# A change to a kernel

A Trainium2 kernel in raw Bass. Each change is traced through the code before it is run; then its result is given, and at the end why.

## The inputs

From the reference program:

~~~python
D_MODEL = 1024
BATCH = 1
SEQ = 256
DEPTH = 4
N_MIXERS = 3
BLOCK = 128
ROPE_THETA = 10000.0
NORM_EPS = 1e-6
A_HEADS = 8
A_HEAD_DIM = D_MODEL // (2 * A_HEADS)
A_V_DIM = 2 * A_HEAD_DIM
A_IN = 4 * A_HEADS * A_HEAD_DIM + A_HEADS * A_V_DIM
B_HEADS = 16
B_HEAD_DIM = D_MODEL // B_HEADS
B_IN = 3 * B_HEADS * B_HEAD_DIM
C_HEADS = 16
C_KV_HEADS = 2
C_GROUP = C_HEADS // C_KV_HEADS
C_HEAD_DIM = 64
WINDOW = 128
C_IN = (C_HEADS + 2 * C_KV_HEADS) * C_HEAD_DIM
ROPE_DIM = 64
FFN_HIDDEN = -(-8 * D_MODEL // (3 * 256)) * 256
N_A = (DEPTH + 2) // 3
N_B = (DEPTH + 1) // 3
N_C = DEPTH // 3
DEPTH_2 = 1
PLE_DIM = 256
HEAD_DIM = 64
ATTN_WIDTH = D_MODEL // 2
ATTN_HEADS = ATTN_WIDTH // HEAD_DIM
SSM_WIDTH = D_MODEL - ATTN_WIDTH
SSM_GROUP = 16
SSM_GROUPS = SSM_WIDTH // SSM_GROUP
SSM_STATE = 64
MIX_WIDTH = ATTN_WIDTH + SSM_WIDTH
IN_WIDTH = 4 * ATTN_WIDTH + 2 * SSM_WIDTH
DILATED_CONFIGS = ((128, 1), (512, 4), (2048, 16))
BLOCK_Q = 128
EPS = 1e-6
DT_MIN = 1e-3
def setup_inputs(seed=0):
    out = dict(first_inputs(seed))
    for name, value in second_inputs(seed + 1).items():
        if name != "x":
            out[name + "_2"] = value
    return out
def setup_inputs(seed=0):
    import zlib
    import numpy as np
    out = dict(_drawn_inputs(seed))
    spreads = {}
    factors = {'c_sinks': 3.933,
     'mix_norm_2': 8.0,
     'q_norm_2': 8.0,
     'k_norm_2': 8.0,
     'lambda_re_2': 64.0,
     'lambda_im_2': 64.0,
     'log_dt_2': 64.0,
     'b_re_2': 64.0,
     'b_im_2': 64.0,
     'c_re_2': 64.0,
     'c_im_2': 64.0,
     'w_glu_2': 4.431,
     'b_glu_2': 64.0,
     'ple_norm_2': 64.0,
     'p_2': 2.914,
     'w_ple_gate_2': 4.347,
     'w_ple_proj_2': 2.92}
    for name, (base, spread) in spreads.items():
        noise = np.random.default_rng([zlib.crc32(name.encode()), seed]).standard_normal(out[name].shape)
        drawn = base * np.exp(spread * noise) if base else spread * noise
        out[name] = __import__('jax').numpy.asarray(drawn.astype(out[name].dtype))
    for name, factor in factors.items():
        out[name] = (out[name] * factor).astype(out[name].dtype)
    return out
~~~

## The kernel

This version passes the check below. Parts that the changes do not touch are left out, as marked.

~~~python
import math
from contextlib import ExitStack
import numpy as np
import concourse.bass as bass
from concourse import mybir
F32 = mybir.dt.float32
F32R = mybir.dt.float32r
I32 = mybir.dt.int32
ALU = mybir.AluOpType
ACT = mybir.ActivationFunctionType
AX = mybir.AxisListType.X
P = 128
TOK = 256
M = TOK // P
D = 1024
KT = D // P
HALF = 32
HD = 64
# ... lines 19 to 24 stand in the diff
SSM_COL = 512
CH = 16
TILES = 16
NEG = -2.0**100
EPS = 1e-6
# ... lines 30 to 35 left out
def constants():
# ... lines 37 to 45 left out
    parts = [
        ("ident", np.eye(P)),
# ... lines 48 to 104 left out
def weight_units():
    out = []
    for li, kind in enumerate(LAYERS):
        out += [(4 * li, k, kt) for ch in in_chunks(kind) for _, _, k, kt in ch]
        out += [(None, k, kt) for ch in out_chunks() for _, _, k, kt in ch]
        gate_up = [(4 * li + 2, k, 4) for k in (0, 4)]
        out += gate_up
        for _ in range(NCH - 1):
# ... lines 113 to 119 left out
def build(nc, a, out, layers=DEPTH):
    ctx = ExitStack()
    with ctx:
        def sb(name, shape, dt=F32):
            return ctx.enter_context(nc.sbuf_tensor(name, shape, dt))
        def sem(name):
            return ctx.enter_context(nc.semaphore(name))
        w_raw = sb("w_raw", [P, RING, UNIT])
        w_head = sb("w_head", [P, RING, UNIT], F32R)
        w_rest = sb("w_rest", [P, RING, UNIT], F32R)
        x = sb("x", [P, M, D])
        tok = sb("tok", [P, M, D])
# ... lines 132 to 138 stand in the diff
        scr_v = sb("scr_v", [P, 2, 512])
        scr_a = sb("scr_a", [P, D])
        qkv = sb("qkv", [P, M, 3072])
        q_t = sb("q_t", [P, 8, TOK])
        k_t = sb("k_t", [P, 8, TOK])
# ... lines 144 to 179 left out
        rstd_x = sb("rstd_x", [P, M])
# ... lines 181 to 198 left out
        def flat(t_, width):
            return t_.rearrange("p a b -> p (a b)")[:, 0:width]
        def four(t_):
            return t_.rearrange("p (i t) -> p i t", i=4)
        def tiles2(t_):
            return t_.rearrange("p (i t) -> p i t", i=2)
# ... lines 205 to 211 left out
        spare = [qkv[:, 1, D * i:D * i + D] for i in range(3)] + [q_t[:, 4:8, :].rearrange("p i t -> p (i t)")]
        tabs = [(spare[0], spare[1]), (spare[2], spare[3]), (flat(scr_v[:, :, :], D), flat(sc[:, :, :], D)), (flat(pr[:, :, :], D), flat(p_t[:, :, :], D))]
        u_t = k_t[:, 4:8, :]
        spent_const = CONSTS["neg_tri"][0]
        s5_area = [tiles2(t_) for t_ in (scr_a[:, 0:512], scr_a[:, 512:1024], gain[:, 0:512], gain[:, 512:1024], flat(gate_s[:, :, :], 512),
                                         flat(hid[:, :, :], 512), const[:, spent_const:spent_const + 512])]
# ... lines 218 to 223 left out
        p_tok = flat(pr[:, :, :], 1536)[:, D:1536].rearrange("p (m c) -> p m c", m=M)
        p_turned = flat(pr[:, :, :], 1536)[:, D:1536].rearrange("p (t c) -> p t c", t=2)
        d_pr = flat(mix[:, :, :], 768)
        d_spread = [flat(sc[:, :, :], 1536)[:, D:D + MAP], flat(p_t[:, :, :], 1536)[:, D:D + MAP]]
# ... lines 228 to 233 stand in the diff
        const_in = sem("const_in")
        ident_in = sem("ident_in")
        masks_in = sem("masks_in")
        masks_done = sem("masks_done")
# ... lines 238 to 244 left out
        rest_done = sem("rest_done")
        unit_used = sem("unit_used")
# ... lines 247 to 264 left out
        xt_head_done = sem("xt_head_done")
        xt_rest_done = sem("xt_rest_done")
        sq_done = sem("sq_done")
        v_step = sem("v_step")
        a_step = sem("a_step")
# ... lines 270 to 275 stand in the diff
        lam_exp = sem("lam_exp")
        lam_there = sem("lam_there")
        ang_done = sem("ang_done")
        trig_done = sem("trig_done")
        s_ready = sem("s_ready")
# ... lines 281 to 335 left out
        FFN_UNITS = 3 * NCH
# ... lines 337 to 348 left out
        def group(t_, g, by_half):
            return t_[:, 4 * (g % 2):4 * (g % 2) + 4, P * (g // 2):P * (g // 2) + P] if by_half else t_[:, 2 * g:2 * g + 2, :]
# ... lines 351 to 357 left out
        GLU_AT = ((4, 0), (5, 0), (7, 0), (7, TOK))
        def glu_bank(j):
            bank, at = GLU_AT[j]
            return ps[:, bank, at:at + TOK]
        def raw_unit(u):
            return FIRST_RAW <= u < FIRST_RAW + RAW_UNITS
        def half_tiles(g, half):
            return [tiles2(t_[:, 512 * half:512 * half + 512]) for t_ in tabs[g]]
# ... lines 366 to 368 left out
        def pieces(u):
            row, k0, kt = WEIGHTS[u]
            if row is None:
                return [(slice(1024 * h, 1024 * h + 1024), None, 2) for h in range(2)]
            n = UNIT // kt
            return [(slice(n * t, n * t + n), gain_t[:, k0 + t, row:row + 1], 1 if n == 512 else t % 2) for t in range(kt)]
        def acc_bank(kind, m, c):
            return {"diff": 2 + 2 * m + c, "stick": 2 + m + 2 * c, "window": C_ACC[m, c]}[kind]
        def closing(kind, u):
            if kind == "ffn":
# ... lines 379 to 386 left out
        def diff_turned(i):
            what, first = D_GROUPS[i]
            return (q_t if what == "q" else k_t)[:, first:first + 2, :]
# ... lines 390 to 393 left out
        def diff_o(t):
            bank, at = (t // 2, 256 * (t % 2)) if t < 4 else ((0, 256 * (t % 2)) if t < 6 else (1, 0) if t == 6 else (6, 0))
            return ps[:, bank, at:at + 256]
# ... lines 397 to 409 left out
        def win_turned(i):
            return k_t[:, 0:2, :] if i == 0 else q_t[:, 2 * i - 2:2 * i, :]
# ... lines 412 to 417 left out
        def cols_of(c):
            return slice(512 * c, 512 * c + 512)
# ... lines 420 to 430 left out
        def _(sp):
            first = CONSTS["inv_freq"][1]
            sp.dma_start(const[:, 0:first], a["constants"][:, 0:first]).then_inc(ident_in, 16)
            sp.dma_start(gain_rows, a["norm_gains"].rearrange("l r d -> (l r) d")).then_inc(gain_rows_in, 16)
            sp.dma_start(x[:, 0, :], a["x"][0, 0:P, :]).then_inc(x_in[0], 16)
            def load(u, more, dst1, src1, dst2, src2):
                if u == FIRST_GATE:
                    sp.wait_ge(tok_ready, TOK_PARTS)
                elif u == FIRST_GATE + RING:
                    sp.wait_ge(unit_used, FIRST_GATE - RING + 1)
                elif u >= RING and raw_unit(u - RING):
                    sp.wait_ge(unit_used, u - RING + 1)
                elif u >= RING:
                    sp.wait_ge(rest_done, quarters(u - RING) + 4 + more * 4)
                there = gate_raw_in if u == FIRST_GATE else raw_in[u % RING]
                sp.dma_start(dst1, src1).then_inc(there, 16)
                sp.dma_start(dst2, src2).then_inc(there, 16)
# ... lines 448 to 452 left out
            for li, kind in enumerate(layer_names):
                for w, chunks in ((w_in[kind][inst[li]], in_chunks(kind)), (w_out[kind][inst[li]], out_chunks())):
                    for chunk in chunks:
                        for c, n, k, kt in chunk:
                            load_cols(u, w, c, n, k, kt)
                            u += 1
                            if u == 1:
                                sp.dma_start(x[:, 1, :], a["x"][0, P:2 * P, :]).then_inc(x_in[1], 16)
                            if u == 3:
                                sp.dma_start(const[:, first:N_CONST], a["constants"][:, first:N_CONST]).then_inc(const_in, 16)
                                sp.dma_start(masks_raw, a["constants"][:, N_CONST:]).then_inc(masks_in, 16)
                gate, up, down = (kmaj(a[f"ffn_w_{n}"][li]) for n in ("gate", "up", "down"))
                def load_gu(u, more, k, col):
                    v = w_raw[:, u % RING, :].rearrange("p (t g n) -> p t g n", t=4, g=2)
                    load(u, more, v[:, :, 0, :], gate[:, k:k + 4, bass.ds(col, FCH)],
                         v[:, :, 1, :], up[:, k:k + 4, bass.ds(col, FCH)])
# ... lines 469 to 481 stand in the diff
            plan = [(w_in2, c) for j in L_ORDER for c in chunks[j]]
            first, second = out_chunks()
            plan += [(w_proj2, (0, D, 0, 2))] + [(w_out2, c) for c in first] + [(w_glu2, (0, 512, 0, 4))] + [(w_out2, c) for c in second]
            plan += [(w_gate2, c) for ch in col_units(D) for c in ch]
# ... lines 486 to 489 left out
            for i, (c, m, lo, hi, _) in enumerate(LAST_PARTS):
                w = slice(512 * c + lo, 512 * c + hi)
                sp.wait_ge(x_out, i + 1)
                sp.dma_start(out[0, P * m:P * m + P, w], x[:, m, w]).then_inc(out_done, 16)
            sp.wait_ge(out_done, 16 * len(LAST_PARTS))
# ... lines 495 to 500 left out
        def _(pool):
# ... lines 502 to 507 left out
            def powers():
                square_, both = s5[:, 0, :], s5[:, 1, :]
                pool.wait_ge(s5_par, 1)
                for j in range(7):
# ... lines 512 to 516 left out
                    step(pool.tensor_tensor(pow_c[:, j + 1, :], pow_c[:, j + 1, :], square_, ALU.subtract))
            def tables(g):
                cs, sn = (four(t_) for t_ in tabs[g])
                pool.memset(cs[:, :, 0:1], 1.0)
                step(pool.memset(sn[:, :, 0:1], 0.0))
                for j in range(8):
                    w = 1 << j
                    pc, pn = (t_[:, j, 4 * g:4 * g + 4].unsqueeze(2).to_broadcast([P, 4, w]) for t_ in (pow_c, pow_s))
                    c0, s0, c1, s1, t_ = cs[:, :, 0:w], sn[:, :, 0:w], cs[:, :, w:2 * w], sn[:, :, w:2 * w], tab_tmp[:, :, 0:w]
                    pool.tensor_tensor(c1, c0, pc, ALU.mult)
                    pool.tensor_tensor(s1, s0, pc, ALU.mult)
                    step(pool.tensor_tensor(t_, s0, pn, ALU.mult))
                    step(pool.tensor_tensor(c1, c1, t_, ALU.subtract))
                    step(pool.tensor_tensor(t_, c0, pn, ALU.mult))
                    last = pool.tensor_tensor(s1, s1, t_, ALU.add)
# ... lines 532 to 561 left out
            pool.tensor_copy(ident_r[:, :], C("ident"))
# ... lines 563 to 565 left out
            pool.tensor_tensor(share_rest[:, :], masks_raw[:, i_:i_ + MAP], masks_r[:, i_:i_ + MAP].bitcast(F32), ALU.subtract)
# ... lines 567 to 573 left out
            diffs = [li for li, kind in enumerate(LAYERS) if kind == "diff"]
            for i, li in enumerate(diffs):
                pool.tensor_scalar(subln[:, i, :], subln[:, i, :], 1.0 - (0.8 - 0.6 * math.exp(-0.3 * li)), None, ALU.mult)
            pool.wait_ge(lam_exp, 1)
            step(pool.tensor_tensor(lam_neg[:, :], lam_e[:, :, 1], lam_e[:, :, 0], ALU.subtract))
            for i, li in enumerate(diffs):
                last = pool.tensor_scalar(lam_neg[:, i:i + 1], lam_neg[:, i:i + 1], -(0.8 - 0.6 * math.exp(-0.3 * li)), None, ALU.add)
# ... lines 581 to 597 left out
            for li, kind in enumerate(layer_names):
                if kind == "diff":
                    rope_adds(4 * M * inst[li])
                if kind == "stick":
                    masks()
                for i in (2 * li, 2 * li + 1):
# ... lines 604 to 615 left out
        def _(act):
            n = dict(turn=0, xt=0, sq=0, bank=0, rstd=0, x=0, pair=0, o=0, oa=0, chain=0, ffn=0)
# ... lines 618 to 626 left out
            def head(u, more=0, between=None, some=(0, 4)):
                if isinstance(more, int) and more == 0 and u >= TOTAL:
# ... lines 629 to 633 left out
                else:
                    act.wait_ge(raw_in[s], 32 * (u // RING + (0 if u == FIRST_GATE + RING else 1)) + more * 32)
                if u == FIRST_GATE:
                    act.wait_ge(unit_used, u - 3 * RING + 1)
                elif u >= RING:
                    act.wait_ge(unit_used, u - RING + 1 + more * RING)
                for i, (w, by, count) in enumerate(quarters_of(u, some)[0]):
                    if between and i == 1:
                        between()
                    ins = act.activation(w_head[:, s, w], raw(u)[:, w], ACT.Copy, scale=1.0 if by is None else by)
                    if count:
                        ins.then_inc(head_done, count)
            def entry(by_half, split=None, norm=True, groups=range(4), there=None):
                for g in groups:
                    n["xt"] += 1
                    act.wait_ge(xt_ready, n["xt"])
                    act.activation(group(xt_head, g, by_half), group_bank(g, by_half), ACT.Copy).then_inc(xt_head_done, 1)
# ... lines 651 to 655 left out
            def gate_turned(i):
# ... lines 657 to 659 left out
                act.activation(group(xt_head, 2 * m + c, True), group_bank(i, True), ACT.Copy).then_inc(xt_head_done, 1)
# ... lines 661 to 667 left out
            def squares_of(some):
                for m, c, bank, ready in some:
                    act.wait_ge(*(ready if isinstance(ready, tuple) else (bank_ready, n["bank"] + ready)))
                    n["sq"] += 1
                    square(ps[:, bank, :], sq4[:, m, c:c + 1], (sq_done, n["sq"]))
            def s5_step_sizes():
                act.wait_ge(s5_in, 16)
                for half in range(2):
                    h_ = slice(64 * half, 64 * half + 64)
# ... lines 677 to 688 left out
            def window(u):
                def turned(i):
                    n["turn"] += 1
                    act.wait_ge(turn_ready, n["turn"])
                    act.activation(win_turned(i), ps[:, 6, :].rearrange("p (t c) -> p t c", t=2), ACT.Copy).then_inc(turn_used, 1)
                def spread_out(t):
# ... lines 695 to 697 left out
                    for c in range(2):
                        last = act.activation(win_p(t)[:, 384 * c:384 * c + 384], win_s(t)[:, c, 0:384], ACT.Copy)
# ... lines 700 to 704 left out
                def xt(g):
                    n["xt"] += 1
                    act.wait_ge(xt_ready, n["xt"])
                    act.activation(group(xt_head, g, False), win_xt(g), ACT.Copy).then_inc(xt_head_done, 1)
# ... lines 709 to 744 left out
            def close(kind, u, before_window=False):
                these, banks = closing(kind, u)
                squares_of(these[0:2])
                if kind == "ffn":
# ... lines 749 to 753 left out
                n["bank"] += banks
# ... lines 755 to 774 left out
            def diff(u, first):
                def chunk_out(j):
                    act.wait_ge(unit_used, u + 2 * j + 2)
                    act.wait_ge(rstd_done, n["rstd"])
                    for m in range(M):
                        last = act.activation(qkv[:, m, cols_of(D_ORDER[j])], ps[:, 2 * (j % 2) + m, :], ACT.Copy, scale=rstd_x[:, m:m + 1])
                    last.then_inc(evac_a, 1)
                def turned(i):
                    n["turn"] += 1
                    act.wait_ge(turn_ready, n["turn"])
                    act.activation(diff_turned(i), ps[:, diff_turn_bank(i), :].rearrange("p (t c) -> p t c", t=2), ACT.Copy).then_inc(turn_used, 1)
                def spread_out(t):
                    act.wait_ge(t_ready, n["pair"] + t + 1)
                    act.activation(spread(t), ps[:, 5, 0:384], ACT.Copy).then_inc(t_done, 1)
# ... lines 789 to 803 left out
                def xt(g):
                    n["xt"] += 1
                    act.wait_ge(xt_ready, n["xt"])
                    act.activation(group(xt_head, g, False), diff_xt(g), ACT.Copy).then_inc(xt_head_done, 1)
# ... lines 808 to 840 left out
            def stick(u):
                xt_before = n["xt"]
                def chunk_out(j):
                    act.wait_ge(unit_used, u + 2 * j + 2)
                    act.wait_ge(rstd_done, n["rstd"])
                    for m in range(M):
                        last = act.activation(qkv[:, m, cols_of(D_ORDER[j])], ps[:, 2 * (j % 2) + m, :], ACT.Copy, scale=rstd_x[:, m:m + 1])
                    last.then_inc(evac_a, 1)
                def turned(i):
                    n["turn"] += 1
                    act.wait_ge(turn_ready, n["turn"])
                    act.activation(diff_turned(i), ps[:, B_BANK[i], :].rearrange("p (t c) -> p t c", t=2), ACT.Copy).then_inc(turn_used, 1)
# ... lines 853 to 864 left out
                def xt(g):
                    n["xt"] += 1
                    act.wait_ge(xt_ready, n["xt"])
                    act.activation(group(xt_head, g, False), stick_xt(g), ACT.Copy).then_inc(xt_head_done, 1)
# ... lines 869 to 893 left out
            def ffn(u, before_window=False):
                f = n["ffn"] * NCH
                def silu(u, more=0, bank=0):
                    act.wait_ge(unit_used, u + more * 3)
                    if bank:
                        act.wait_ge(hid_done, f + 1)
# ... lines 900 to 929 stand in the diff
                u += FFN_UNITS
                return close("ffn", u, before_window)
            def s5_weights_there(i):
                dst = (b_t, c_t)[i // 2]
                for r_ in range(2):
                    act.wait_ge(wt_ready, i + r_ + 1)
                    act.activation(dst[:, r_, :, :].rearrange("p k c -> p (k c)"), ps[:, 2 + i + r_, :], ACT.Copy).then_inc(wt_done, 1)
            def dilated(u):
                def out_of(j, dst, func):
                    for m in range(M):
                        act.wait_ge(*((in_half, j + 1) if m == 0 else (unit_used, u + 2 * j + 2)))
                        act.activation(dst[:, m, :], ps[:, m, :], func, scale=rstd_x[:, m:m + 1]).then_inc(in_out, 1)
                def turned(dst, bank, by=1.0):
                    n["turn"] += 1
                    act.wait_ge(turn_ready, n["turn"])
                    act.activation(dst, ps[:, bank, :].rearrange("p (t c) -> p t c", t=2), ACT.Copy, scale=by).then_inc(turn_used, 1)
# ... lines 946 to 964 left out
                def spread_out(t):
# ... lines 966 to 968 left out
                    for c in range(2):
                        last = act.activation(d_spread[c], ps[:, 2 + c, 0:MAP], ACT.Copy)
                    last.then_inc(t_done, 1)
                def o_copied(g):
                    act.wait_ge(o_turned, g + 1)
                    act.activation(o_t[:, 2 * g:2 * g + 2, :], ps[:, 7, :].rearrange("p (t c) -> p t c", t=2), ACT.Copy).then_inc(o_there, 1)
                def proj_copied(m):
                    for j in range(2):
                        act.wait_ge(*((unit_used, u + PROJ + 1) if (m, j) == (1, 1) else (proj_ready, 2 * m + j + 1)))
                        act.activation(proj[j][:, m, :], ps[:, j, :], ACT.Copy).then_inc(proj_out, 1)
# ... lines 979 to 985 left out
                def ssm_copied(j):
                    act.wait_ge(ssm_done, j + 1)
                    act.activation(xt_head[:, 4 + j, :], gs_t[:, j, :], ACT.Copy).then_inc(ssm_head, 1)
                act.wait_ge(rstd_done, n["rstd"])
                out_of(0, tok[:, :, 512:1024], ACT.Copy)
# ... lines 991 to 995 left out
                out_of(1, tok[:, :, 0:512], ACT.Copy)
# ... lines 997 to 1000 left out
                out_of(2, tok[:, :, 512:1024], ACT.Copy)
# ... lines 1002 to 1005 left out
                out_of(3, v_d, ACT.Copy)
                head(u + 10)
                turned(q_t[:, 0:2, :], 2)
                turned(k_t[:, 0:2, :], 3, qk_gain)
                head(u + 11)
                out_of(4, ga_d, ACT.Silu)
                turned(q_t[:, 2:4, :], 7)
                exp(0)
                turned(k_t[:, 2:4, :], 7, qk_gain)
# ... lines 1015 to 1045 left out
                n["bank"] += 2
# ... lines 1047 to 1067 left out
            for li, kind in enumerate(layer_names):
                n["rstd"] += 1
                if kind == "diff":
                    u = diff(u, li == 0)
# ... lines 1072 to 1076 left out
                u = ffn(u, layer_names[li + 1:li + 2] == ["window"])
# ... lines 1078 to 1088 left out
            for j, m, lo, hi, ready in LAST_PARTS:
                act.wait_ge(*((bank_ready, n["bank"] + ready) if ready < 3 else (unit_used, u + ready - 1)))
                act.activation(qkv[:, m, 512 * j + lo:512 * j + hi], ps[:, 2 * j + m + lo // 256, 0:hi - lo], ACT.Sigmoid, scale=rstd_x[:, m:m + 1]).then_inc(evac_a, 1)
            assert u + 4 == TOTAL
        @block.vector
        def _(dve):
            n = dict(chain=0, xt=0, sq=0, bank=0, add=0, rstd=0, pair=0, o=0, ffn=0, rope=0)
# ... lines 1096 to 1099 left out
            def rest(u, more=0, some=(0, 4)):
                if isinstance(more, int) and more == 0 and u >= TOTAL:
# ... lines 1102 to 1104 left out
                for w, by, count in these:
                    there += count
                    dve.wait_ge(head_done, quarters(u) + there + (0 if count else 1) + more * 4 * RING)
                    hd = w_head[:, s, w].bitcast(F32)
                    if by is None:
                        ins = dve.tensor_tensor(w_rest[:, s, w], w_raw[:, s, w], hd, ALU.subtract)
                    else:
                        ins = dve.scalar_tensor_tensor(w_rest[:, s, w], raw(u)[:, w], by, hd, ALU.mult, ALU.subtract)
                    if count:
                        ins.then_inc(rest_done, count)
            def xt_rest_of(g, by_half):
                n["xt"] += 1
                dve.wait_ge(xt_head_done, n["xt"])
                dve.tensor_tensor(group(xt_rest, g, by_half), group_bank(g, by_half), group(xt_head, g, by_half).bitcast(F32),
                                  ALU.subtract).then_inc(xt_rest_done, 1)
            def gate_rest(i):
# ... lines 1121 to 1123 left out
                dve.tensor_tensor(group(xt_rest, 2 * m + c, True), group_bank(i, True), group(xt_head, 2 * m + c, True).bitcast(F32),
                                  ALU.subtract).then_inc(xt_rest_done, 1)
            def rsqrt(sums, width, count, rows=None):
                v, h, w, y, out_ = (t_[:, 0:width] for t_ in (rows or (ms, rs_h, rs_a, rs_b, rstd)))
# ... lines 1128 to 1151 left out
            def posted(part, squares, last=False):
                m, c, bank, _ = part
# ... lines 1154 to 1196 left out
            def norm_of_x():
# ... lines 1198 to 1210 left out
                dve.scalar_tensor_tensor(rstd_x[:, :], w, 1.5 * 0.375, y, ALU.add, ALU.mult).then_inc(rstd_done, 1)
# ... lines 1212 to 1287 left out
            def dilated(u):
                def turned_in(h):
                    g, half = h // 2, h % 2
                    cs, sn = half_tiles(g, half)
                    t_, z0, z1, _ = s5_piece[h]
# ... lines 1293 to 1301 left out
                    dve.tensor_tensor(t_, br, sn, ALU.mult).then_inc(bu_taken, 1)
                    dve.wait_ge(bu_taken, h + 1)
                    step(dve.tensor_tensor(z1, z1, t_, ALU.subtract))
                def turned_out(h):
                    g, half = h // 2, h % 2
                    cs, sn = half_tiles(g, half)
                    t_, z0, z1, e_ = s5_piece[h]
# ... lines 1309 to 1334 left out
                def gated(t):
# ... lines 1336 to 1353 left out
                def ssm_rest_of(j):
                    dve.wait_ge(ssm_head, j + 1)
                    dve.tensor_tensor(xt_rest[:, 4 + j, :], gs_t[:, j, :], xt_head[:, 4 + j, :].bitcast(F32), ALU.subtract).then_inc(ssm_rest, 1)
# ... lines 1357 to 1430 left out
            def window(u):
                def chunk_out(s):
                    dve.wait_ge(unit_used, u + s + 1)
                    for m in range(M):
# ... lines 1435 to 1438 left out
                        else:
                            k2 = qkv[:, m, 1280:1536].rearrange("p (h r d) -> p h r d", h=2, r=2)
                            dve.tensor_scalar(qkv[:, m, 1152:1280], src[:, 128:256], rstd_x[:, m:m + 1], None, ALU.mult)
                            last = rope([k2[:, :, 0, :], k2[:, :, 1, :]], src[:, 0:128].rearrange("p (h d) -> p h d", d=HD), m, 2)
                    last.then_inc(evac_v, 1)
                def peak(t):
# ... lines 1445 to 1451 left out
                    dve.tensor_tensor(v(sink_m), sk, v(mx), ALU.subtract)
# ... lines 1453 to 1462 left out
                def xt(g):
                    n["xt"] += 1
                    dve.wait_ge(xt_head_done, n["xt"])
                    dve.tensor_tensor(group(xt_rest, g, False), win_xt(g), group(xt_head, g, False).bitcast(F32), ALU.subtract)\
# ... lines 1467 to 1508 left out
            def diff(u, li, o_before):
# ... lines 1510 to 1527 left out
                def mixed(t):
# ... lines 1529 to 1533 left out
                    step(dve.tensor_scalar(rcp_l[:, b, :], rcp[:, b, :], lam_neg[:, inst[li]:inst[li] + 1], None, ALU.mult))
# ... lines 1535 to 1541 left out
                def heads_norm(some):
# ... lines 1543 to 1546 left out
                    for t in range(lo, hi):
                        for m in range(M):
                            at = 2 * (t - lo) + m
                            last = dve.scalar_tensor_tensor(tok[:, m, P * t:P * t + P], diff_o(t)[:, P * m:P * m + P], rstd[:, at:at + 1],
                                                            subln[:, inst[li], :], ALU.mult, ALU.mult)
                    last.then_inc(tok_ready, 1)
                def xt(g):
                    n["xt"] += 1
                    dve.wait_ge(xt_head_done, n["xt"])
                    dve.tensor_tensor(group(xt_rest, g, False), diff_xt(g), group(xt_head, g, False).bitcast(F32), ALU.subtract)\
# ... lines 1557 to 1586 left out
            def stick(u):
                def chunk_out(j):
                    dve.wait_ge(unit_used, u + 2 * j + 2)
                    for m in range(M):
                        last = dve.tensor_scalar(qkv[:, m, cols_of(D_ORDER[j])], ps[:, 2 * (j % 2) + m, :], rstd_x[:, m:m + 1],
# ... lines 1592 to 1599 left out
                def xt(g):
                    n["xt"] += 1
                    dve.wait_ge(xt_head_done, n["xt"])
                    dve.tensor_tensor(group(xt_rest, g, False), stick_xt(g), group(xt_head, g, False).bitcast(F32), ALU.subtract)\
# ... lines 1604 to 1624 left out
                rest(u + 13 + RING)
                residual("stick", u + 16)
                return u + 16
            def ffn(u, widen=False):
                f = n["ffn"] * NCH
# ... lines 1630 to 1646 stand in the diff
                hidt(1)
                if widen:
                    b_widened(0)
# ... lines 1650 to 1655 stand in the diff
                v = u + 3 * (NCH - 3)
                if widen:
                    b_widened(1)
                rest(v + 5 + RING)
                if widen:
                    c_widened()
                hidden(NCH - 1)
                rest(v + 6 + RING, some=(0, 2))
                dve.wait_ge(hidt_head, f + NCH)
                dve.tensor_tensor(LAST_HT[1], ps[:, 6, :].rearrange("p (t c) -> p t c", t=2), LAST_HT[0].bitcast(F32), ALU.subtract)\
                   .then_inc(hidt_rest, 1)
                rest(v + 6 + RING, some=(2, 4))
                n["ffn"] += 1
# ... lines 1669 to 1683 left out
            step(dve.tensor_scalar(ang[:, 2:4, :, :], ang[:, 2:4, :, :], ROUND, None, ALU.subtract))
# ... lines 1685 to 1698 left out
            for li, kind in enumerate(layer_names):
                o_sum += 8 if kind == "diff" else 0
                o_a[li] = o_sum
# ... lines 1702 to 1704 left out
            for li, kind in enumerate(layer_names):
                m_ = MIXER[kind]
                if kind == "diff":
                    u = diff(u, li, o_a[li] - 8)
# ... lines 1709 to 1712 left out
                u = ffn(u, kind == "stick")
                residual("ffn", u, kind == "stick")
# ... lines 1715 to 1718 left out
            for i, (c, m, lo, hi, _) in enumerate(LAST_PARTS):
                w = slice(512 * c + lo, 512 * c + hi)
# ... lines 1721 to 1725 left out
        def _(pe):
            n = dict(xt=0, turn=0, ev_a=0, ev_v=0, rope=0, tok=0, x=0, o_a=0, o_v=0, pair=0, o=0, ffn=0)
            ident = C("ident")
# ... lines 1729 to 1743 left out
            HT = (ht_head, ht_rest)
            entering = {}
            def turn_x(g):
                pe.wait_ge(*entering["x"][g])
                pe.wait_ge(xt_rest_done, n["xt"] - 1)
                for t in range(4):
                    k, m = 4 * (g % 2) + t, g // 2
                    last = pe.transpose(ps[:, 6 + g % 2, P * t:P * t + P], x[:, m, P * k:P * k + P], ident)
# ... lines 1752 to 1828 left out
            def closing_products(kind, u, xt, second, after_turns):
                def bank(m, c):
                    return ps[:, acc_bank(kind, m, c), :]
                pe.wait_ge(xt_head_done, xt + 4)
                for c in range(2):
                    for k in (6, 7):
                        by_heads(bank(0, c), XT, k, 0, (u + c) % RING, 512 * (k % 4), 512)
                for c in range(2):
                    for k in (6, 7):
                        by_w_rest(bank(0, c), XT, k, 0, (u + c) % RING, 512 * (k % 4), 512)
                    pe.wait_ge(xt_rest_done, xt + 4)
                    for k in (6, 7):
                        last = by_x_rest(bank(0, c), XT, k, 0, (u + c) % RING, 512 * (k % 4), 512, k == 7)
                    last.then_inc(bank_ready, 1)
                for c in range(2):
                    for k in range(second[c], KT):
                        if c == 1 and k == KT - after_turns:
                            first_half_turned()
                        last = product(bank(1, c), XT, k, 1, (u + c) % RING, 512 * (k % 4), 512, k == 0, k == KT - 1)
# ... lines 1848 to 1908 left out
            def late_rows_turned():
# ... lines 1910 to 1913 left out
                pe.transpose(ps[:, 5, KT * R:KT * R + PAR], s5_rows, ident[0:PAR, 0:PAR]).then_inc(late_turned, 1)
# ... lines 1915 to 2307 left out
            def window(u):
# ... lines 2309 to 2347 left out
                def weights_turned(t):
                    pe.wait_ge(e_done, pair + t + 1)
                    b = t % 2
                    for c in range(2):
                        for i, run in enumerate((seg(pr, b, 1, c)[:, 0:P], seg(pr, b, 1, c)[:, P:2 * P], seg(pr, b, 0, c))):
                            last = pe.transpose(win_s(t)[:, c, P * i:P * i + P], run, ident)
# ... lines 2354 to 2369 left out
                def tok_turned(g):
# ... lines 2371 to 2375 left out
                    for t in range(2):
                        for m in range(M):
                            k = 2 * g + t
                            last = pe.transpose(ps[:, C_XT[g], TOK * t + P * m:TOK * t + P * m + P], tok[:, m, P * k:P * k + P], ident)
# ... lines 2380 to 2442 left out
            def stick(u):
# ... lines 2444 to 2456 left out
                def turn_group(i):
# ... lines 2458 to 2461 left out
                    for t in range(2):
                        for m in range(M):
                            c = (1024 if what == "k" else 0) + P * (first + t)
                            last = pe.transpose(ps[:, B_BANK[i], TOK * t + P * m:TOK * t + P * m + P], qkv[:, m, c:c + P], ident)
                    last.then_inc(turn_ready, 1)
                def maps(t):
# ... lines 2468 to 2470 left out
                    half = [slice(HD * c, HD * c + HD) for c in range(2)]
                    for c, r in enumerate(half):
                        pe.matmul(z_map(t)[:, c, 0:256], k_t[r, t, 0:P], q_t[r, t, :], start=True, stop=True, skip_group_check=True)
                    for c, r in enumerate(half):
                        last = pe.matmul(z_map(t)[:, c, 256:384], k_t[r, t, P:2 * P], q_t[r, t, P:2 * P], start=False, stop=True,
# ... lines 2476 to 2485 left out
                def values(t):
# ... lines 2487 to 2490 left out
                    heads = [slice(HD * c, HD * c + HD) for c in range(2)]
# ... lines 2492 to 2544 left out
            def ffn(u):
                f = n["ffn"] * NCH
                def gate_up(u, more=0, bank=0, between=lambda: None):
                    for half in range(2):
                        for t in range(4):
                            pe.wait_ge(rest_done, 4 * (u + half) + t + 1 + more * 4 * RING)
                            if (half, t) == (1, 2):
                                between()
                            for m in range(M):
# ... lines 2554 to 2564 stand in the diff
                def down(u, c, more=0, first=False):
                    pe.wait_ge(hidt_rest, f + c + 1 + more)
                    tiles = [(t, m, j) for t in range(2) for m in range(M) for j in range(2)]
                    if first:
                        tiles.sort(key=lambda tmj: tmj[1])
                    for t, m, j in tiles:
                        if first and (t, m, j) == (0, 1, 0):
                            pe.wait_ge(hid_done, f + 2)
                        if (m, j) == (0, 0):
                            pe.wait_ge(rest_done, 4 * u + 2 * t + 2 + more * 4 * RING)
                        last = down_product(u, t, m, j, first=first)
                    last.then_inc(unit_used, 1)
                def two_last(u):
                    v = u + 1
                    pe.wait_ge(hidt_rest, f + NCH - 1)
                    for t in range(2):
                        pe.wait_ge(rest_done, 4 * u + 2 * t + 2)
                        down_product(u, t, 0, 0)
                        if t:
                            turn_hidden(NCH - 1)
                        down_product(u, t, 0, 1)
                    pe.wait_ge(hidt_head, f + NCH)
# ... lines 2587 to 2591 left out
                    for j in range(2):
                        for t in range(2):
                            by_w_rest(ps[:, 2 + j, :], LAST_HT, t, 0, v % RING, 1024 * t + 512 * j, 512)
                        pe.wait_ge(hidt_rest, f + NCH)
# ... lines 2596 to 2602 left out
                    for j in range(2):
                        if j:
                            first_half_turned()
                        for t in range(2):
                            last = down_product(v, t, 1, j, LAST_HT, last_=True)
# ... lines 2608 to 2619 stand in the diff
                return u + 4
            pe.wait_ge(ident_in, 16)
            u = 0
            for li, kind in enumerate(layer_names):
                m_ = MIXER[kind]
                if kind == "window":
                    narrow_entry(u, 2 * li)
                elif li:
# ... lines 2628 to 2638 left out
                u = ffn(u)
# ... lines 2640 to 2647 left out
def kernel(**inputs):
# ... lines 2649 to 2652 left out
    for name in [*_INS, "constants"]:
        v = constants() if name == "constants" else np.ascontiguousarray(inputs[name])
        arrays[f"in_{name}_dram"] = v
        args[name] = nc.dram_tensor(f"in_{name}_dram", v.shape, mybir.dt.from_np(v.dtype), kind="ExternalInput").ap()
    out = nc.dram_tensor("out_0_dram", (1, TOK, D), F32, kind="ExternalOutput").ap()
# ... lines 2658 to 2660 left out
~~~

## The check

Each version is built for the chip and then run in the instruction-level simulator with its race detector on. The run must end, and the outputs must be finite and agree with the reference within bounds. A version can fail by a data race, a semaphore race, a deadlock, NaN or inf, wrong values, a read of memory that it has not written, or a refusal by the build. The simulator fills memory that was never written with NaN and refuses most reads of bytes that still belong to an earlier tile.

## Change 1, to the kernel above

~~~diff
--- before.py
+++ after.py
@@ -19,6 +19,7 @@
 FFN = 2816
 FCH = 256
 NCH = FFN // FCH
+BY_DMA = NCH - 2
 RING = 3
 UNIT = 2048
 DEPTH = 4
@@ -132,7 +133,7 @@
         xt_head = sb("xt_head", [P, KT, TOK], F32R)
         xt_rest = sb("xt_rest", [P, KT, TOK], F32R)
         gate_s = sb("gate_s", [P, M, FCH])
-        hid = sb("hid", [P, M, FCH])
+        hid = sb("hid", [P, 2, TOK])
         ht_head = sb("ht_head", [P, 2, TOK], F32R)
         ht_rest = sb("ht_rest", [P, 2, TOK], F32R)
         gain = sb("gain", [P, D])
@@ -228,6 +229,12 @@
         o_t = gate_th
         ps = ctx.enter_context(nc.psum_tensor("ps", [P, 8, 512], F32))
         masks_raw = flat(sc[:, :, :], len(MASKS) * MAP)
+        hid_blocks = q_t[:, 0:2, :].rearrange("p i t -> p (i t)")
+        hid_there = k_t[:, 0:2, :].rearrange("p i t -> p (i t)")
+        hid_way = nc.dram_tensor("hid_way", (P, 2 * TOK), F32).ap()
+        arrived = hid_there.rearrange("p (a g j) -> p g a j", a=4, g=4)
+        def in_order(t_):
+            return t_.rearrange("p t (m a j) -> p (t m) a j", m=M, a=4)
         def C(name):
             lo, hi = CONSTS[name]
             return const[:, lo:hi]
@@ -270,6 +277,9 @@
         silu_done = sem("silu_done")
         hid_done = sem("hid_done")
         hidt_ready = sem("hidt_ready")
+        hid_turned = sem("hid_turned")
+        hid_out = sem("hid_out")
+        hid_in = sem("hid_in")
         hidt_head = sem("hidt_head")
         hidt_rest = sem("hidt_rest")
         lam_sum = sem("lam_sum")
@@ -469,13 +479,30 @@
                 def load_down(u, more, t):
                     v = w_raw[:, u % RING, :].rearrange("p (t n) -> p t n", t=2)
                     load(u, more, v[:, 0:1, :], down[:, bass.ds(t, 1), :], v[:, 1:2, :], down[:, bass.ds(t + 1, 1), :])
+                def hidden_out(c, more=0):
+                    sp.wait_ge(hid_turned, BY_DMA * li + c + more)
+                    sp.dma_start(hid_way[:, :], hid_blocks).then_inc(hid_out, 16)
+                def hidden_in(c, more=0):
+                    sp.wait_ge(hid_out, 16 * (BY_DMA * li + c) + more * 16)
+                    for b in range(4):
+                        rows = slice(32 * b, 32 * b + 32)
+                        sp.dma_start(hid_there[rows, :].rearrange("p (a e) -> p a e", a=4),
+                                     hid_way[:, P * b:P * b + P].rearrange("(a i) e -> i a e", a=4)).then_inc(hid_in, 16)
                 load_gu(u, 0, 0, 0)
                 load_gu(u + 1, 0, 4, 0)
-                with sp.Fori(0, NCH - 1) as i:
-                    load_gu(u + 2, i * 3, 0, (i + 1) * FCH)
-                    load_gu(u + 3, i * 3, 4, (i + 1) * FCH)
-                    load_down(u + 4, i * 3, i * 2)
+                for i in range(2):
+                    load_gu(u + 2 + 3 * i, 0, 0, (i + 1) * FCH)
+                    load_gu(u + 3 + 3 * i, 0, 4, (i + 1) * FCH)
+                    load_down(u + 4 + 3 * i, 0, 2 * i)
+                with sp.Fori(0, NCH - 3) as i:
+                    load_gu(u + 8, i * 3, 0, (i + 3) * FCH)
+                    hidden_out(1, i)
+                    load_gu(u + 9, i * 3, 4, (i + 3) * FCH)
+                    hidden_in(1, i)
+                    load_down(u + 10, i * 3, i * 2 + 4)
                 u += 2 + 3 * (NCH - 1)
+                hidden_out(BY_DMA)
+                hidden_in(BY_DMA)
                 load_down(u, 0, 2 * (NCH - 1))
                 u += 1
             chunks = col_units(3072)
@@ -900,30 +927,34 @@
                     for m in range(M):
                         last = act.activation(gate_s[:, m, :], ps[:, bank + m, 0:FCH], ACT.Silu, scale=rstd_x[:, m:m + 1])
                     last.then_inc(silu_done, 1)
-                def hidt(c, more=0):
-                    act.wait_ge(hidt_ready, f + c + 1 + more)
+                def hidt_first():
+                    act.wait_ge(hidt_ready, 2 * n["ffn"] + 1)
                     act.activation(ht_head[:, :, :], ps[:, 6, :].rearrange("p (t c) -> p t c", t=2), ACT.Copy).then_inc(hidt_head, 1)
+                def hidt(c, down_before, more=0):
+                    act.wait_ge(unit_used, down_before + 1 + more * 3)
+                    act.wait_ge(hid_in, 64 * (BY_DMA * n["ffn"] + c) + more * 64)
+                    act.activation(in_order(ht_head), arrived, ACT.Copy).then_inc(hidt_head, 1)
                 head(u + RING)
                 act.wait_ge(rstd_done, n["rstd"])
                 silu(u + 2)
                 head(u + 1 + RING)
-                hidt(0)
+                hidt_first()
                 silu(u + 4, bank=4)
                 head(u + 2 + RING)
                 head(u + 3 + RING)
                 head(u + 4 + RING)
-                hidt(1)
+                hidt(1, u + 4)
                 with act.Fori(0, NCH - 3) as i:
                     head(u + 5 + RING, i)
                     silu(u + 7, i)
                     head(u + 6 + RING, i)
                     head(u + 7 + RING, i)
-                    hidt(2, i)
+                    hidt(2, u + 7, i)
                 v = u + 3 * (NCH - 3)
                 head(v + 5 + RING)
                 silu(v + 7)
                 head(v + 6 + RING, some=(0, 2))
-                act.wait_ge(hidt_ready, f + NCH)
+                act.wait_ge(hidt_ready, 2 * n["ffn"] + 2)
                 act.activation(LAST_HT[0], ps[:, 6, :].rearrange("p (t c) -> p t c", t=2), ACT.Copy).then_inc(hidt_head, 1)
                 head(v + 6 + RING, some=(2, 4))
                 n["ffn"] += 1
@@ -1630,17 +1661,26 @@
                 def hidden(c, more=0, bank=0):
                     dve.wait_ge(silu_done, f + c + 1 + more)
                     for m in range(M):
-                        last = dve.scalar_tensor_tensor(hid[:, m, :], ps[:, bank + m, FCH:2 * FCH], rstd_x[:, m:m + 1], gate_s[:, m, :], ALU.mult, ALU.mult)
+                        up, gated = (t_.rearrange("p (t c) -> p t c", t=2) for t_ in (ps[:, bank + m, FCH:2 * FCH], gate_s[:, m, :]))
+                        last = dve.scalar_tensor_tensor(hid[:, :, P * m:P * m + P], up, rstd_x[:, m:m + 1], gated, ALU.mult, ALU.mult)
                     last.then_inc(hid_done, 1)
+                def blocks_turned(c, more=0):
+                    dve.wait_ge(hid_done, f + c + 1 + more)
+                    dve.transpose(hid_blocks.rearrange("p (b g j) -> p g b j", b=4, g=4),
+                                  hid.rearrange("p t (m b i) -> p (t m) b i", m=M, b=4)).then_inc(hid_turned, 1)
+                def hidt_first():
+                    dve.wait_ge(hidt_head, f + 1)
+                    dve.tensor_tensor(ht_rest[:, :, :], ps[:, 6, :].rearrange("p (t c) -> p t c", t=2), ht_head[:, :, :].bitcast(F32),
+                                      ALU.subtract).then_inc(hidt_rest, 1)
                 def hidt(c, more=0):
                     dve.wait_ge(hidt_head, f + c + 1 + more)
-                    dve.tensor_tensor(ht_rest[:, :, :], ps[:, 6, :].rearrange("p (t c) -> p t c", t=2), ht_head[:, :, :].bitcast(F32),
-                                      ALU.subtract).then_inc(hidt_rest, 1)
+                    dve.tensor_tensor(in_order(ht_rest), arrived, in_order(ht_head).bitcast(F32), ALU.subtract).then_inc(hidt_rest, 1)
                 rest(u + RING)
                 hidden(0)
                 rest(u + 1 + RING)
-                hidt(0)
+                hidt_first()
                 hidden(1, bank=4)
+                blocks_turned(1)
                 rest(u + 2 + RING)
                 rest(u + 3 + RING)
                 rest(u + 4 + RING)
@@ -1650,6 +1690,7 @@
                 with dve.Fori(0, NCH - 3) as i:
                     rest(u + 5 + RING, i)
                     hidden(2, i)
+                    blocks_turned(2, i)
                     rest(u + 6 + RING, i)
                     rest(u + 7 + RING, i)
                     hidt(2, i)
@@ -2554,11 +2595,11 @@
                                 last = product(ps[:, bank + m, :], XT, 4 * half + t, m, (u + half) % RING, 512 * t, 512,
                                                half + t == 0, half == 1 and t == 3)
                         last.then_inc(unit_used, 1)
-                def turn_hidden(c, more=0):
-                    pe.wait_ge(hid_done, f + c + 1 + more)
+                def turn_hidden(c):
+                    pe.wait_ge(hid_done, f + c + 1)
                     for t in range(2):
                         for m in range(M):
-                            last = pe.transpose(ps[:, 6, TOK * t + P * m:TOK * t + P * m + P], hid[:, m, P * t:P * t + P], ident)
+                            last = pe.transpose(ps[:, 6, TOK * t + P * m:TOK * t + P * m + P], hid[:, t, P * m:P * m + P], ident)
                     last.then_inc(hidt_ready, 1)
                 def down_product(u, t, m, j, of=HT, first=False, last_=False):
                     return product(ps[:, 2 + 2 * m + j, :], of, t, m, u % RING, 1024 * t + 512 * j, 512, first and t == 0, last_ and t == 1)
@@ -2608,12 +2649,12 @@
                         last.then_inc(unit_used if j else bank_ready, 1)
                 gate_up(u + 2, bank=4, between=lambda: turn_hidden(0))
                 down(u + 4, 0, first=True)
-                turn_hidden(1)
                 with pe.Fori(0, NCH - 3) as i:
+                    pe.wait_ge(hid_done, f + 2 + i)
                     gate_up(u + 5, i)
                     down(u + 7, 1, i)
-                    turn_hidden(2, i)
                 u += 2 + 3 * (NCH - 2)
+                pe.wait_ge(hid_done, f + NCH - 1)
                 gate_up(u)
                 two_last(u + 2)
                 n["ffn"] += 1
~~~

### Trace

1. The hunks in order.
 - Constant `BY_DMA = NCH - 2`: NCH = 2816/256 = 11, so 9.
 - `hid` goes from [P, 2, 256] to [P, 2, TOK] with TOK = 256. The bytes are the same, but the order is now (feature tile t, token half m).
 - New views: `hid_blocks` on `q_t[:, 0:2]`, `hid_there` on `k_t[:, 0:2]`, DRAM `hid_way` [128, 512], `arrived`, and `in_order`.
 - New semaphores `hid_turned`, `hid_out`, `hid_in`.
 - SP: two load trips unrolled, a loop of 8 trips with `hidden_out` and `hidden_in`, and a final pair.
 - ACT: `hidt_first` reads bank 6; `hidt` reads `arrived` after `unit_used` and `hid_in`.
 - DVE: `hidden` writes the new layout, `blocks_turned` is added, and `hidt` is split.
 - PE: `turn_hidden` serves only chunks 0 and 10, with plain `hid_done` waits in the places of the removed turns.

2. Is the layout right? `hidden` puts feature 128t + c of token 128m + p at `hid[p, t, 128m + c]`. Set p = 32a + j, c = 32b + i, g = 2t + m. The input view `p (t m) b i` merges strides 256 and 128, which is legal. A 32x32 block transpose stays within a partition quadrant, so `hid_blocks[32a + i, 128b + 32g + j] = hid[32a + j, g, b, i]`. The reload for b takes `hid_way[32a + i, 128b + e]` to `hid_there[32b + i, 128a + e]`, with e = 32g + j. `arrived[32b + i, g, a, j]` is therefore feature 32b + i of tile t, token 128m + 32a + j. `in_order(ht_head)` indexes (t m), a, j the same way. The values land where `down_product` expects them.

3. Are the operands legal? The transpose reads and writes SBUF, with innermost runs of 32 and 128 partitions; the Trainium skill describes exactly this transpose as independent 32x32 blocks going to SBUF. It does not say how the instruction walks a three-dimensional free pattern; both views list the 16 blocks in the same order. Each reload DMA has a destination of [32, 4, 128] with partitions in dim 0 only; the partition regrouping `(a i) e -> i a e` is on the DRAM side, so the rule that later dims never step partitions is kept. In DVE `hidt`, both SBUF inputs start at partition 0. `in_order` and `hid.rearrange` act on the tensor handle without slicing, where nearby printed lines slice first; whether a handle accepts that is not settled by the printed code.

4. Counts on the DMA chain, layer li. SP loop trip i waits for `hid_turned` 9li + 1 + i. Trip 0 gives 1, trip 4 gives 5, trip 7 gives 8, and `hidden_out(BY_DMA)` waits for 9. DVE increments once before its loop and 8 times in it: 9. `hid_out` gets 16 per chunk and is awaited at 16, 32, ..., 144. `hid_in` gets 4 x 16 = 64; ACT waits for 64 x (9n + c), with c = 1 before the loop and 2 + i up to 9. Every wait needs the full increments, and chunk c + 1 cannot add to them until chunk c is consumed (step 6). `hidt_ready` now rises twice per layer and is awaited at 2n + 1 and 2n + 2. `hidt_head` and `hidt_rest` still rise 1 + 9 + 1 = 11 times.

5. Load indices: the unrolled trips cover u+2..u+7 with columns 1 and 2 and down rows 0 and 2. Loop trip 0 loads u+8, u+9 at column 3 and u+10 at row 4; trip 7 loads u+29..u+31 at column 10 and row 18. The last down unit is u+32 at row 20. All 33 units are loaded once.

6. Can chunk c + 1 overwrite the buffers of chunk c? DVE executes `hidt(1)` before the loop's `blocks_turned(2, i)`. That `hidt` waits for `hidt_head`, which ACT raises after `hid_in`, which follows SP's wait on `hid_out`. So the outgoing DMA has finished reading `hid_blocks`. `hidden_out` for chunk 2 waits for `hid_turned`, raised after DVE's read of `arrived`, so both `hid_way` and `hid_there` are free when SP writes them again. `hid` itself: `hidden(2)` follows `hidt(1)`, which depends on `hid_turned` 1. `hidden(1)` follows `hidt_first`, which depends on PE's `turn_hidden(0)`. `blocks_turned` has its own completion wait, `hid_done, f + c + 1`, so same-engine read-after-write is covered. No overlap remains here.

7. The removed PE turns also ordered writes to `ht_head`. Could ACT overwrite it during `down(c - 1)`? `hidt(1, u + 4)` waits for `unit_used` u + 5, which is completion of down unit u + 4. In the loop it waits for u + 8 + 3i: u + 8 for chunk 2, u + 29 for chunk 9, with down units u + 7 and u + 28. `down` itself waits for `hidt_rest`, so DVE's earlier read is covered too. `ht_rest` is written after the `hidt_head` that follows this wait.

8. Gate banks and `gate_s`: PE now waits for `hid_done, f + 2 + i` before each gate-up. Trip 0 covers chunk 1 finished (banks 4, 5) and chunk 0 (banks 0, 1). Trip 7 waits for f + 9. After the loop, f + NCH - 1 = f + 10 means chunk 9 is finished. So chunk c + 1 products never enter banks DVE still reads, and `silu` cannot overwrite `gate_s` early, since it waits for those products. Bank 6 is read by `hidt_first` and next written by `turn_hidden(10)`, after `hidt_rest, f + NCH - 1`.

9. Can SP hold back a load that the awaited chunk needs? `hidden_out(1)` needs `hidden(1)` and `blocks_turned(1)`; DVE needs only units up to u + 4 before that. Load u + 8 waits for the rest of u + 5 and load u + 9 for that of u + 6, both before DVE's `hidt(1)`. ACT reaches `hidt(1)` after `head(u + 7)`, already loaded. In the middle, trip 4 awaits chunk 5, whose DVE steps need up to `rest(u + 17)`, while SP has loaded through u + 20. At the end, chunk 9 needs up to `rest(u + 29)`, and u + 31 is loaded before `hidden_out(BY_DMA)`. PE's `down` for chunk 1 waits only for `hidt_rest`. No cycle appears.

10. Borrowed memory: `tabs` uses `q_t[:, 4:8]` and `u_t` uses `k_t[:, 4:8]`, so tiles 0:2 are disjoint from them. Attention in each layer uses tiles 0:2 before its feed-forward part, and the next layer rewrites them after it. Where `b_widened`, `c_widened` and `LAST_HT` live is left out; printed lines show no other owner of tiles 0:2 then. If `LAST_HT` lay there, its write follows `hidt_rest` for chunk 9 anyway.

11. Weighing: no printed line yields a race, a count error or a cycle. The riskiest new access is ACT's write of `ht_head` without the PE turn before it, closed by `act.wait_ge(unit_used, down_before + 1 + more * 3)`. What remains open is the builder's treatment of the transpose views and unseen aliases. The forecast is a pass.

Verdict before the run: it passes the check (chance of passing: 77 in 100).

### Result

The version passed the check. It also gave the right result on a Trainium2 chip.

## Why change 1 passed

A near version failed with a data race:

~~~text
PsumBankConflict: PSUM bank conflict (core 0): PE WRITE(ps) and the earlier Activation READ(ps) both use PSUM bank 0, partitions 0-31, and nothing orders them: the earlier instruction is Activation instruction #188 and engine PE is only synchronized with Activation instructions through #184.
Prior Instruction I-1569 : ACT Activation wait:S[unit_used]>=R[Activation_tmp_1566] out=[dt.float32@gate_s_set:[[512, 128], [1, 256]]] in=[dt.float32@ps_set:[[4096, 128], [1, 256]], 0, dt.float32@rstd_x_set:[[2, 128], [1, 1]], 0] func=ActivationFunctionType.Silu 
[cut]
~~~

From that version to this one:

~~~diff
--- before.py
+++ after.py
@@ -2651,7 +2651,9 @@
                 down(u + 4, 0, first=True)
                 with pe.Fori(0, NCH - 3) as i:
+                    pe.wait_ge(hid_done, f + 2 + i)
                     gate_up(u + 5, i)
                     down(u + 7, 1, i)
                 u += 2 + 3 * (NCH - 2)
+                pe.wait_ge(hid_done, f + NCH - 1)
                 gate_up(u)
                 two_last(u + 2)
~~~

The likeliest break was the removed `turn_hidden` calls. Each also made PE wait on `hid_done` before reusing the gate-up banks.

`gate_up(u + 5, i)` writes banks 0 and 1 on every trip. On trip 1 it overwrites chunk 2, which ACT's `silu` and DVE's `hidden` read. `pe.wait_ge(hid_done, f + 2 + i)` is f + 3 there, meaning chunks 0 to 2 are done. `hidden` first waits on `silu_done`, so this covers both readers. After trip 7, `pe.wait_ge(hid_done, f + NCH - 1)` is f + 10 and covers chunk 9.

The near version lacks exactly those two waits. Its `down(u + 7, 1, i)` on trip 0 waits for `hidt_rest` f + 2, chunk 1 only. The message names a PE write and ACT's earlier bank 0 `Silu` read, with a register-held `unit_used` target, so the read is likely `silu(u + 7, i)` in the loop. Trip 0 was already covered by `turn_hidden(0)` and the f + 2 wait inside `down`. In the kernel before, `turn_hidden(2, i)` carried the protection.

The rule comes from the message and the Trainium skill's PSUM page: two engines must not touch one bank and quadrant unordered. The passing version also ran right on the chip; no chip run of the near one is shown.

The trace in hindsight. Step 8 decided it: it put the new waits before the bank 0 and 1 writes with the right counts, though it named only DVE's read where the message names ACT's, and step 11 ranked the `ht_head` write as riskier.

One false step: step 9's "PE's `down` for chunk 1 waits only for `hidt_rest`". `down` also waits on `rest_done`; for unit u + 7 that comes from `rest(u + 4 + RING)`, ahead of DVE's `hidt(1)`, so no cycle follows.

Step 3 left open the handle `rearrange` and the transpose's walk over its blocks, and step 10 rested on left-out aliases. The pass and the right chip result settle all three for this kernel.

To carry over. When a change removes an instruction from a loop on one engine, list the waits that went with it and check which PSUM bank reuse by its neighbours depended on them, on the second trip and after the loop as well as the first.
